# A change to a kernel

A Trainium2 kernel in Tile. Each change is traced through the code before it is run; then its result is given, and at the end why.

## The inputs

From the reference program:

~~~python
D_MODEL = 1024
BATCH = 1
SEQ = 128
DEPTH = 2
DEC_BATCH = 1
DEC_SEQ = 256
PAST_LEN = 128
GRID_W = 64
HEAD_DIM = 64
N_MOD = 9
D_FF = 2816
FFN_RES = 0.5
H_A = 8
NA_ROWS = 8
NA_COLS = 16
NA_KEY_COLS = 2 * NA_COLS
C_B = 512
CONV_W = 3
C_POOL = 512
POOL_WINDOWS = (2, 4, 8, 16)
N_POOL = 4
HQ_D = 8
HKV_D = 2
GQA_GROUP = HQ_D // HKV_D
ROPE_BASE = 10000.0
Q_BLOCK = 128
N_EVEN = (DEPTH + 1) // 2
N_ODD = DEPTH // 2
EVEN_IN = 3 * H_A * HEAD_DIM + 3 * C_B
EVEN_MIX = H_A * HEAD_DIM + C_B
ODD_IN = C_POOL + (HQ_D + 2 * HKV_D) * HEAD_DIM
ODD_MIX = C_POOL + HQ_D * HEAD_DIM
RMS_EPS = 1e-6
NEG_INF = -1e30
kernel_name = "hybrid_diffusion_prefix_trunk_step"
_drawn_inputs = setup_inputs
def setup_inputs(seed: int = 0) -> dict:
    key = jax.random.key(seed)
    ks = jax.random.split(key, 32)
    D = D_MODEL
    def nrm(k, shape, s):
        return jax.random.normal(k, shape, jnp.float32) * s
    return {
        "x_prompt": nrm(ks[0], (BATCH, SEQ, D), 1.0),
        "x_sample": nrm(ks[1], (DEC_BATCH, DEC_SEQ, D), 1.0),
        "cache_a_k": nrm(ks[2], (DEC_BATCH, N_EVEN, H_A, PAST_LEN, HEAD_DIM), 1.0),
        "cache_a_v": nrm(ks[3], (DEC_BATCH, N_EVEN, H_A, PAST_LEN, HEAD_DIM), 1.0),
        "cache_d_k": nrm(ks[4], (DEC_BATCH, N_ODD, HKV_D, PAST_LEN, HEAD_DIM), 1.0),
        "cache_d_v": nrm(ks[5], (DEC_BATCH, N_ODD, HKV_D, PAST_LEN, HEAD_DIM), 1.0),
        "c": nrm(ks[6], (DEC_BATCH, D), 1.0),
        "c_ctx": nrm(ks[7], (D,), 1.0),
        "mod_w": nrm(ks[8], (DEPTH, D, N_MOD * D), 0.5 * D ** -0.5),
        "mod_b": nrm(ks[9], (DEPTH, N_MOD * D), 0.01),
        "norm_w": 1.0 + nrm(ks[10], (DEPTH, 6, D), 0.05),
        "ffn_w1": nrm(ks[11], (DEPTH, 2, D, 2 * D_FF), D ** -0.5),
        "ffn_w2": nrm(ks[12], (DEPTH, 2, D_FF, D), D_FF ** -0.5),
        "ev_w_in": nrm(ks[13], (N_EVEN, D, EVEN_IN), D ** -0.5),
        "ev_rpb": nrm(ks[14], (N_EVEN, H_A, 2 * NA_ROWS - 1, 2 * NA_COLS - 1), 0.1),
        "ev_conv_w": nrm(ks[15], (N_EVEN, CONV_W, C_B), CONV_W ** -0.5),
        "ev_conv_b": nrm(ks[16], (N_EVEN, C_B), 0.01),
        "ev_w_out": nrm(ks[17], (N_EVEN, EVEN_MIX, D), EVEN_MIX ** -0.5),
        "od_w_in": nrm(ks[18], (N_ODD, D, ODD_IN), D ** -0.5),
        "od_pool_w": nrm(ks[19], (N_ODD, N_POOL, C_POOL // N_POOL, C_POOL // N_POOL), (C_POOL // N_POOL) ** -0.5),
        "od_pool_scale": 1.0 + nrm(ks[20], (N_ODD, C_POOL), 0.05),
        "od_q_norm": 1.0 + nrm(ks[21], (N_ODD, HEAD_DIM), 0.05),
        "od_k_norm": 1.0 + nrm(ks[22], (N_ODD, HEAD_DIM), 0.05),
        "od_w_out": nrm(ks[23], (N_ODD, ODD_MIX, D), ODD_MIX ** -0.5),
    }
def setup_inputs(seed=0):
    import zlib
    import numpy as np
    out = dict(_drawn_inputs(seed))
    spreads = {}
    factors = {'cache_a_k': 2.936,
     'cache_d_k': 5.179,
     'cache_d_v': 4.203,
     'mod_b': 2.866,
     'ev_rpb': 8.0,
     'ev_conv_b': 8.0,
     'od_pool_scale': 4.589,
     'od_q_norm': 8.0}
    for name, (base, spread) in spreads.items():
        noise = np.random.default_rng([zlib.crc32(name.encode()), seed]).standard_normal(out[name].shape)
        drawn = base * np.exp(spread * noise) if base else spread * noise
        out[name] = __import__('jax').numpy.asarray(drawn.astype(out[name].dtype))
    for name, factor in factors.items():
        out[name] = (out[name] * factor).astype(out[name].dtype)
    return out
~~~

## The kernel

This version passes the check below. Parts that the changes do not touch are left out, as marked.

~~~python
from contextlib import ExitStack, contextmanager
import numpy as np
import concourse.bacc as bacc
import concourse.bass as bass
import concourse.tile as tile
from concourse import mybir
from concourse.bass_utils import run_bass_kernel_spmd
from concourse.masks import make_identity
F32 = mybir.dt.float32
F32R = mybir.dt.float32r
BF16 = mybir.dt.bfloat16
I32 = mybir.dt.int32
# ... lines 13 to 15 left out
P = 128
D = 1024
KC = D // P
NT = 3
TOK = NT * P
NF = 22
EPS = 1e-6
RS = -0.5
# ... lines 24 to 26 left out
HALF_BUFS = 3
class Trunk:
    def __init__(self, ctx, tc, io):
        self.ctx, self.tc, self.nc, self.io = ctx, tc, tc.nc, io
        nc = self.nc
        pool = lambda name, bufs=1, **kw: ctx.enter_context(tc.tile_pool(name=name, bufs=bufs, **kw))
        self.cp = pool("const")
        self.sp = pool("small", 2)
# ... lines 35 to 60 left out
        nc.vector.tensor_scalar(self.nwT, self.nwT, RS, None, op0=ALU.mult)
        for j in range(6):
            nc.vector.tensor_scalar(self.mbT[:, j, 1, :], self.mbT[:, j, 1, :], 1.0, None, op0=ALU.add)
        self.xh = self.cp.tile([P, KC, TOK], F32R, tag="xh", name="xh")
        self.xl = self.cp.tile([P, KC, TOK], F32R, tag="xl", name="xl")
        self.gates, self.shift, self.scale = {}, {}, {}
    def name(self, s):
        self.uid += 1
        return f"{s}_{self.uid}"
    def psum(self, bank):
        return self.pp.tile([P, 512], F32, tag=f"B{bank}", name=self.name(f"psB{bank}"))
# ... lines 72 to 75 left out
        self.index = {k: i for i, k in enumerate(order)}
        assert len(self.index) == len(order)
        self.loaded = 0
        self.raw = {}
# ... lines 80 to 84 left out
        self.half_alloc = {}
        self.prepped = 0
        self.live = set()
# ... lines 88 to 97 left out
    def load_upto(self, i):
        while self.loaded <= min(i, len(self.order) - 1) and len(self.raw) < RAW_BUFS:
            src, n = self.unit_src(self.order[self.loaded])
            raw = self.wp.tile([P, 2048], F32, tag="raw", name=self.name("raw"), bufs=RAW_BUFS)
# ... lines 102 to 104 left out
    def prep(self, count, defer=False):
        nc = self.nc
        later = []
        for _ in range(count):
            if self.prepped == len(self.half_list):
                break
            ih = self.half_list[self.prepped]
            i, h = ih
            special = ih in self.half_alloc
            self.load_upto(i)
            if i not in self.raw:
                break
            if not special:
                if len(self.live) == HALF_BUFS:
                    break
                self.live.add(ih)
            raw, n = self.raw[i]
            n2 = n // 2
            src = raw[:, h * n2 : (h + 1) * n2]
            if special:
                hi, lo = self.half_alloc.pop(ih)()
            else:
                hi = self.wp.tile([P, 1024], F32R, tag="whi", name=self.name("whi"), bufs=HALF_BUFS)
                lo = self.wp.tile([P, 1024], F32R, tag="wlo", name=self.name("wlo"), bufs=HALF_BUFS)
            hi, lo = hi[:, :n2], lo[:, :n2]
            nc.scalar.copy(hi, src)
            sub = lambda lo=lo, src=src, hi=hi: nc.vector.tensor_tensor(lo, src, hi.bitcast(F32), ALU.subtract)
            if defer:
                later.append(sub)
            else:
                sub()
            self.halves[ih] = (hi, lo)
            if h == 1:
# ... lines 138 to 143 stand in the diff
        self.load_upto(self.top + RAW_BUFS - 1)
        return i
    def half(self, key, h, ahead=HALF_BUFS - 1, hold=False):
        i = self.use(key)
        if self.current is not None:
            self.live.discard(self.current)
        need = self.half_pos[(i, h)] + 1 - self.prepped
        self.prep(max(0, need))
        assert (i, h) in self.halves, (key, h)
        self.prep(max(0, self.half_pos[(i, h)] + 1 + ahead - self.prepped))
        self.current = None if hold else (i, h)
        return self.halves.pop((i, h))
    def release(self, key, h):
        self.live.discard((self.index[key], h))
    def mod_begin(self, r, bank):
        if r % 3 == 2:
            self.mod_aux = self.sp.tile([P, 512], F32, tag="maux", name=self.name("maux"), bufs=1)
            self.nc.gpsimd.dma_start(self.mod_aux, self.io["mod_aux"][r // 3])
    def mod_pe(self, key, bank):
        _, r, u = key
        i = self.use(key)
        self.load_upto(i)
        raw, _ = self.raw.pop(i)
        if u == 0:
            self.mod_begin(r, bank)
            self.mod_ps = self.psum(bank)
        for kk in range(2):
            k = 2 * u + kk
            for g in range(4):
                self.nc.tensor.matmul(
                    self.mod_ps[32 * g : 32 * g + 32, 0:256], self.csT[:, k, :],
# ... lines 175 to 180 stand in the diff
        i = self.index[key]
        def piece(kk, c):
            def run():
                if kk == c == 0:
                    self.use(key)
                    self.load_upto(i)
                    if u == 0:
                        self.mod_begin(r, bank)
                        self.mod_acc = self.cp.tile([P, 2, D], F32, tag="macc", name=self.name("macc"))
                k = 2 * u + kk
                w = self.raw[i][0][:, kk * D : (kk + 1) * D]
                acc, sc = self.mod_acc[:, c, :], self.csT[:, k, c : c + 1]
                if k == 0:
                    nc.vector.tensor_scalar(acc, w, sc, None, op0=ALU.mult)
                else:
                    nc.vector.scalar_tensor_tensor(acc, w, sc, acc, op0=ALU.mult, op1=ALU.add)
                if kk == c == 1:
                    del self.raw[i]
            return run
        def reduce():
            self.mod_ps = self.psum(bank)
            for c in range(2):
                for g in range(4):
                    nc.tensor.matmul(
# ... lines 205 to 220 stand in the diff
            res = self.mod_vec(kind)
            for j in range(2):
                src = tp[:, j * P : (j + 1) * P].rearrange("p (g c) -> p c g", c=32)[:, 0:2, :]
                dst = res.rearrange("p c (g j) -> p c g j", j=2)[:, :, :, j]
                per = lambda v: v.rearrange("p (g j) -> p g j", j=2)[:, :, j].unsqueeze(1).to_broadcast([P, 2, 4])
                nc.vector.tensor_tensor(dst, src, per(self.mbT[:, s, kind, :]), ALU.add)
                if kind == 1:
                    nc.vector.tensor_tensor(dst, dst, per(self.nwT[:, s, :]), ALU.mult)
# ... lines 229 to 235 stand in the diff
                nc.gpsimd.dma_start(scr[c], rows.rearrange("(g c) n -> g c n", c=32)[:, c, :])
            gate = self.cp.tile([P, 2, D], F32, tag="gate", name=self.name("gate"))
            nc.gpsimd.dma_start(
                gate.rearrange("p c d -> p (c d)"),
                scr.rearrange("c g n -> (c g n)").partition_broadcast(P),
            )
            self.gates[s] = gate
    def rstd_of(self, ss, n=1, ss2=None):
# ... lines 244 to 256 left out
        if n == 1:
            nc.vector.scalar_tensor_tensor(a, y, y, v, op0=ALU.mult, op1=ALU.mult)
        else:
            nc.vector.tensor_tensor(a, y, y, ALU.mult)
            nc.vector.tensor_tensor(a, a, v, ALU.mult)
        nc.vector.scalar_tensor_tensor(z, a, 3.0, y, op0=ALU.subtract, op1=ALU.mult)
        return z
# ... lines 264 to 291 stand in the diff
        def squares():
            st["ss"] = self.squares([self.x[:, t, 0:512], self.x[:, t, 512:1024]])
        def rstd():
            st["z"] = self.rstd_of(st["ss"][:, 0:1], ss2=st["ss"][:, 1:2])
        def scale():
            xn = self.cp.tile([P, D], F32, tag="xn", name=self.name("xn"))
            nc.vector.tensor_scalar(xn[:, 0:512], self.x[:, t, 0:512], st["z"], None, op0=ALU.mult)
            nc.scalar.activation(xn[:, 512:], self.x[:, t, 512:], AF.Copy, scale=st["z"])
            return xn
        return squares, rstd, scale
    def transpose_x(self, xn, banks):
        tp = [self.psum(b) for b in banks]
# ... lines 304 to 307 left out
    def evac_steps(self, t, tp, s):
        nc = self.nc
        cond = 0 if t == 0 else 1
        st = {}
        def modulate():
            st["tmp"] = [self.sp.tile([P, 4, P], F32, tag=f"xtmp{q}", name=self.name("xtmp"), bufs=1)
                         for q in range(2)]
            for c in range(4):
                nc.vector.tensor_scalar(
                    st["tmp"][0][:, c, :], tp[0][:, c * P : (c + 1) * P],
                    self.scale[s][:, cond, c : c + 1], self.shift[s][:, cond, c : c + 1],
                    op0=ALU.mult, op1=ALU.add,
                )
                k = 4 + c
                nc.scalar.activation(
# ... lines 323 to 336 stand in the diff
    def order_end(self):
        self.ordered.close()
    def mm3(self, out, ah, al, bh, bl, first, last):
        nc = self.nc
# ... lines 341 to 347 stand in the diff
        chunks = [(k, h) for k in units for h in range(2)]
        for c, al in special.items():
            self.half_alloc[(self.index[chunks[c][0]], chunks[c][1])] = al
        def emit(t, c, w, last):
            wh, wl = w
            ah, al = act(c)
            for h in range(2):
                self.mm3(
# ... lines 356 to 374 stand in the diff
                for c in tail if t else ():
                    emit(t, c, ws[c], c == tail[-1])
                for f in self.post_steps(t, acc[t], s):
                    f()
                dst = self.io["y_prompt"] if t == 0 else self.io["y_sample"][(t - 1) * P : t * P]
                nc.sync.dma_start(dst, self.x[:, t, :])
            return None
        for f in self.post_steps(0, acc[0], s):
            f()
# ... lines 384 to 431 stand in the diff
        tc, nc = self.tc, self.nc
        es = ExitStack()
# ... lines 434 to 439 stand in the diff
        big = lambda: fp.tile([P, 3 * TOK], F32R, tag="g", name=self.name("g"), bufs=14)
        groups = {}
        def g_of(f):
            j = f // 3
            if j not in groups:
                if j < 7:
                    groups[j] = (big(), big())
# ... lines 447 to 452 left out
        def gate_up(f, pg, pu, cols):
            n = cols.stop - cols.start
            gh, gl = g_of(f)
            sil = sil_tile()
            nc.scalar.activation(sil[:, :n], pg[:, :n], AF.Silu)
            gt = fp.tile([P, TOK], F32, tag="gt", name=self.name("gt"), bufs=2)
            nc.vector.tensor_tensor(gt[:, :n], pu[:, :n], sil[:, :n], ALU.mult)
            self.split(gh[:, cols], gl[:, cols], gt[:, :n])
        def mm_half(ps2, w, h, cols):
            n = cols.stop - cols.start
            for gu in range(2):
                for kk in range(4):
                    k = 4 * h + kk
                    c0 = kk * 256 + gu * P
                    self.mm3(ps2[gu][:, :n], w[0][:, c0 : c0 + P], w[1][:, c0 : c0 + P],
                             self.xh[:, k, cols], self.xl[:, k, cols], k == 0, k == KC - 1)
        if s == 0:
            for u in range(3):
                gate_up(u, banks[2 * u], banks[2 * u + 1], slice(0, TOK))
# ... lines 472 to 494 stand in the diff
                    self.mm3(pn[u][:, 0:256], self.xh[:, k, t2], self.xl[:, k, t2], ws[n][0][:, c], ws[n][1][:, c],
                             k == 0, k == KC - 1)
                if h == 1:
                    gn = sil_tile()
                    nc.scalar.activation(gn[:, 0:P], pn[u][:, 0:P], AF.Silu)
                    nc.vector.tensor_tensor(gn[:, 0:P], pn[u][:, P:256], gn[:, 0:P], ALU.mult)
# ... lines 501 to 513 stand in the diff
                    todo.append(run_t2(n))
                    self.release(units[n // 2], n % 2)
# ... lines 516 to 545 stand in the diff
        nc, io = self.nc, self.io
        with self.tc.tile_pool(name="start", bufs=1, reuse_waits="tile") as tp:
            raw0 = {}
            def load(g):
                for v in range(2):
                    raw0[g, v] = tp.tile([P, KC, 256], F32, tag=f"m0_{g}_{v}", name=f"m0_{g}_{v}")
                    nc.sync.dma_start(raw0[g, v], io["mod_first"][g, v])
# ... lines 553 to 557 left out
            for t in range(NT):
                squares, rstd, scale = self.stat_steps(t)
                squares(), rstd()
                ps = self.transpose_x(scale(), (2 * t, 2 * t + 1))
# ... lines 562 to 566 left out
            banks = [self.psum(b) for b in range(6)]
            for g in range(4):
                po = self.psum(7)
                for v in range(2):
                    ps = self.psum(6)
# ... lines 572 to 575 left out
                    rows = self.sp.tile([P, 256], F32, tag="mrow", name=self.name("mrow"), bufs=1)
# ... lines 577 to 580 left out
                    for j in range(2):
                        k = 2 * g + j
                        src = po[:, 4 * v + 2 * j : 4 * v + 2 * j + 2]
# ... lines 584 to 589 left out
                for j in range(2):
                    k = 2 * g + j
                    tmp = self.sp.tile([P, TOK], F32, tag=f"xtmp{j}", name=self.name("xtmp"), bufs=1)
# ... lines 593 to 611 left out
    def softmax(self, mp, src, n, t_scale, neg, dst=None):
# ... lines 613 to 616 left out
        self.nc.scalar.activation(p, src, AF.Exp, bias=neg, scale=t_scale, accum_out=l)
# ... lines 618 to 625 left out
        nc.vector.tensor_reduce(m, src, axis=AX.X, op=ALU.max, negate=True)
# ... lines 627 to 629 left out
    def attention_steps(self, mp, qk, kk, vstat, bias_fn, qscale, mh, ml):
# ... lines 631 to 634 left out
        for n in range(len(items) + depth):
# ... lines 636 to 638 left out
            if n < len(items):
# ... lines 640 to 654 left out
                else:
# ... lines 656 to 658 left out
                    for g in range(2):
                        src = sp[:, g * P : (g + 1) * P]
                        qs = qscale(i, g, 0) if callable(qscale) else qscale
                        probs[n].append(self.softmax(mp, src, 128, qs, self.neg_max(src, qs)))
            m = n - depth
            if m >= 0:
                i, e, t = items[m]
                tp = self.psum(5)
# ... lines 667 to 694 left out
    def mixer(self, s, p1, p2, fill, rest):
        es, ea = ExitStack(), ExitStack()
        pool = lambda e, n: e.enter_context(self.tc.tile_pool(name=f"{n}{s}", bufs=1, reuse_waits="tile"))
        op = pool(es, "mix")
        mh = op.tile([P, 8, TOK], F32R, tag="mh", name=self.name("mh"))
        ml = op.tile([P, 8, TOK], F32R, tag="ml", name=self.name("ml"))
        self.more_pool = lambda e, n: pool(e, n)
        (self.even if s == 1 else self.odd)(p1, fill, rest, pool(ea, "att"), mh, ml)
# ... lines 703 to 711 stand in the diff
        for kk in range(rows):
            k = (2 * key[1] + h) * rows + kk
            for b, (c0, c1) in enumerate(blocks):
# ... lines 715 to 721 stand in the diff
        def early(n):
            k, h = halves[n]
            ws.append(self.half(k, h, ahead=0, hold=True))
            for t in range(2):
                self.moving(ps, k, h, ws[-1], rows, width, t, blocks)
        def late():
            ps[2] = [self.psum(b) for b in banks[2]]
            for n in range(3):
# ... lines 730 to 736 stand in the diff
            for t in range(NT):
                self.moving(ps, k, h, w, rows, width, t, blocks)
        return ps
    def proj_tile(self, key, h, bank, between=None):
        wh, wl = self.half(key, h)
        ps = self.psum(bank)
# ... lines 743 to 750 left out
    def even(self, p1, fill, rest, mp, mh, ml):
        nc, io = self.nc, self.io
# ... lines 753 to 757 left out
        nc.gpsimd.dma_start(kT[:, :, 256:384], io["cache_a_kT"])
        nc.gpsimd.dma_start(cv, io["cache_a_v"])
        nc.gpsimd.dma_start(cw, io["conv"])
        qv = qz.rearrange("p (i e) q -> p i e q", e=2)
# ... lines 762 to 768 stand in the diff
        def evac_q(i, ps):
            nc.vector.tensor_scalar(qz[0:64, 2 * i, :], ps[0:64, :TOK], 0.125, None, op0=ALU.mult)
            nc.scalar.activation(qz[64:128, 2 * i + 1, :], ps[64:128, :TOK], AF.Copy, scale=0.125)
        def evac_k(i, ps):
            nc.scalar.copy(kT[:, i, 0:256], ps[:, 128:384])
            nc.vector.tensor_copy(kT[:, i, 384:512], ps[:, 0:128])
            if i == 3:
                nc.gpsimd.dma_start(io["state_a_k"], kT[:, :, 384:512])
# ... lines 777 to 799 left out
        def get_bias(i, e):
            h = 2 * i + e
            if h < 8 and h not in bias:
                bias[h] = mp.tile([P, 2, 384], F32, tag="bias", name=self.name("bias"), bufs=2)
                nc.gpsimd.dma_start(bias[h], io["rpb"][h])
# ... lines 805 to 809 left out
            lambda i, e, c: (v[:, (1, 2, 0, 0)[c], (2 * i + e) * 64 : (2 * i + e) * 64 + 64] if c != 2
                             else cv[:, (2 * i + e) * 64 : (2 * i + e) * 64 + 64]),
            get_bias, 1.0, lambda i: mh[:, i, :], lambda i: ml[:, i, :],
# ... lines 813 to 818 stand in the diff
                kind, j = EV_TILES[key[1]][h]
                step = None
                if kind in ("xb", "cg", "bg"):
                    step = lambda: next(att, None)
                    step()
                ps = self.proj_tile(key, h, n % 2, step)
                n += 1
                evac[kind](j, ps)
        for _ in att:
            pass
    def odd(self, p1, fill, rest, mp, mh, ml):
        nc, io = self.nc, self.io
# ... lines 831 to 834 left out
        pw = mp.tile([P, 4, P], F32, tag="pw", name="pw")
        psc = mp.tile([P, 4], F32, tag="psc", name="psc")
        pm = mp.tile([P, 4, 640], F32, tag="pm", name="pm")
        qkn = mp.tile([P, 4, 64], F32, tag="qkn", name="qkn")
        un = mp.tile([P, 3, 512], F32, tag="un", name="un")
        nc.gpsimd.memset(kz, 0.0)
        nc.gpsimd.dma_start(qkn.rearrange("p a d -> p (a d)"), io["qk_norm"].partition_broadcast(P))
# ... lines 842 to 861 stand in the diff
            raw = qp.tile([P, 12, 64], F32, tag="qraw", name=self.name("qraw"), bufs=2)
            nc.scalar.copy(raw[:, 0:8, :], pq.rearrange("p (h d) -> p h d", d=64))
            nc.scalar.copy(raw[:, 8:12, :], pkv[:, 0:256].rearrange("p (h d) -> p h d", d=64))
            nc.scalar.copy(v[:, t, :], raw[:, 10:12, :].rearrange("p h d -> p (h d)"))
            r10 = raw[:, 0:10, :]
            sq = qp.tile([P, 10, 64], F32, tag="sq", name=self.name("sq"), bufs=1)
            nc.scalar.activation(sq, r10, AF.Square, scale=0.125)
            ss = mp.tile([P, 10], F32, tag="ss10", name=self.name("ss10"), bufs=2)
            nc.vector.tensor_reduce(ss, sq, axis=AX.X, op=ALU.add)
            z = self.rstd_of(ss, n=10)
            qs[t] = mp.tile([P, 8], F32, tag=f"qs{t}", name=self.name("qs"))
# ... lines 873 to 875 left out
            for a, (h0, h1) in enumerate(((0, 8), (8, 10))):
# ... lines 877 to 885 left out
                for b in range(2):
                    nc.vector.tensor_tensor(wv[:, b], xv[:, 1 - b], sinE[:, b : b + 1, :].to_broadcast([P, n, 32]),
                                            ALU.mult)
                nc.vector.tensor_tensor(x, x, cosE.to_broadcast([P, n, 64]), ALU.mult)
                nc.vector.tensor_tensor(x, x, sq[:, h0:h1, :], ALU.add)
            if t == 0:
                nc.gpsimd.dma_start(io["state_d_k"], raw[:, 8:10, :].rearrange("p h d -> p (h d)"))
# ... lines 893 to 909 stand in the diff
            if n < NT:
                raws[n] = qk_finish(n)
# ... lines 912 to 915 left out
            w = self.half(k, h)
            if n == 0:
                ups[2] = [self.psum(1)]
            for t in range(NT):
                self.moving(ups, k, h, w, 2, 512, t, [(0, 512)])
        qk_transpose(2, raws[2])
        for t in range(NT):
            (nc.scalar.copy if t != 1 else nc.vector.tensor_copy)(un[:, t, :], ups[t][0])
# ... lines 924 to 930 stand in the diff
            nc.tensor.matmul(ps[:, 0:P], un[:, 0, c], pm[:, g, 0:P], start=True, stop=True)
            pl = mp.tile([P, TOK], F32, tag="pl", name=self.name("pl"), bufs=2)
            nc.scalar.copy(pl, ps[:, :TOK])
            yp = self.psum(7)
            nc.tensor.matmul(yp[:, :TOK], pw[:, g, :], pl, start=True, stop=True)
            yc = mp.tile([P, TOK], F32, tag="yc", name=self.name("yc"), bufs=1)
            nc.vector.tensor_scalar(yc, yp[:, :TOK], psc[:, g : g + 1], None, op0=ALU.mult)
            self.split(mh[:, g, :], ml[:, g, :], yc)
        att = self.attention_steps(
# ... lines 940 to 944 left out
            lambda i, e: None, lambda i, e, t: qs[t][:, 2 * i + e : 2 * i + e + 1],
            lambda i: mh[:, 4 + i, :], lambda i: ml[:, 4 + i, :],
        )
# ... lines 948 to 953 stand in the diff
    [("xb", 0), ("cg", 0)], [("bg", 0), ("xb", 1)], [("cg", 1), ("bg", 1)],
    [("xb", 2), ("cg", 2)], [("bg", 2), ("xb", 3)], [("cg", 3), ("bg", 3)],
# ... lines 956 to 968 stand in the diff
        out.insert(first + (j * (last - first)) // max(1, len(extra)) + j, e)
    return out
def plan():
    phases = []
    for s in range(6):
        l, j = divmod(s, 3)
        if j != 1:
            w = 2 * l + j // 2
            b1 = [("w1", w, f) for f in range(22)]
            b2 = [("w2", w, f) for f in range(11)]
        elif l == 0:
            b1 = [("ev_v", i) for i in range(2)] + [("ev_in", i) for i in range(10)]
            b2 = [("ev_out", i) for i in range(4)]
# ... lines 982 to 989 stand in the diff
    return phases, order
def build(ctx, tc, io):
    tr = Trunk(ctx, tc, io)
    phases, order = plan()
# ... lines 994 to 999 stand in the diff
    f = lambda a: np.ascontiguousarray(np.asarray(a))
    a = {}
    a["x_prompt"] = f(i["x_prompt"][0])
    a["x_sample"] = f(i["x_sample"][0])
    cond = np.stack([np.asarray(i["c_ctx"]), np.asarray(i["c"])[0]], axis=-1)
    a["cond"] = f(cond.reshape(KC, P, 2).transpose(1, 0, 2))
# ... lines 1006 to 1034 left out
    rows = list(range(512)) + [512 + h * 64 + d for h in heads for d in range(64)]
# ... lines 1036 to 1054 left out
    pm = np.zeros((4, P, 640), np.float32)
# ... lines 1056 to 1082 left out
    io, feed = {}, {}
    for name, arr in arrays.items():
        io[name] = nc.dram_tensor("in_" + name, arr.shape, F32, kind="ExternalInput").ap()
        feed["in_" + name] = arr
    for name, shape in OUTS.items():
        io[name] = nc.dram_tensor("out_" + name, shape, F32, kind="ExternalOutput").ap()
# ... lines 1089 to 1098 left out
~~~

## The check

Each version is built for the chip and then run in the instruction-level simulator with its race detector on. The run must end, and the outputs must be finite and agree with the reference within bounds. A version can fail by a data race, a semaphore race, a deadlock, NaN or inf, wrong values, a read of memory that it has not written, or a refusal by the build. The simulator fills memory that was never written with NaN and refuses most reads of bytes that still belong to an earlier tile. Tile gives a tile its slot at its first write; tiles of one tag take their slots in the order in which the code first writes them, while other ready work may be reordered; a deadlock over slots is found when the kernel is built.

## Change 1, to the kernel above

~~~diff
--- before.py
+++ after.py
@@ -138,6 +138,9 @@
                 del self.raw[i]
             self.prepped += 1
         return later
+    def spare_half(self):
+        t = self.cp.tile([P, 2, D], F32, tag="macc", name=self.name("macc")).bitcast(F32R)
+        return t[:, 0, :], t[:, 1, :]
     def use(self, key):
         i = self.index[key]
         self.top = max(self.top, i)
@@ -175,6 +178,11 @@
                     raw[:, kk * D + 256 * g : kk * D + 256 * (g + 1)],
                     start=(k == 0), stop=(k == KC - 1),
                 )
+    def mod_unit(self, key, bank):
+        self.mod_pe(key, bank)
+        if key[2] == 3:
+            self.mod_rows(key[1])
+            self.mod_finish(key[1], bank)
     def mod_dve(self, key, bank):
         nc = self.nc
         _, r, u = key
@@ -205,16 +213,31 @@
                         self.mod_ps[32 * g : 32 * g + 32, 0:256], self.ones[:, c, :],
                         self.mod_acc[:, c, 256 * g : 256 * (g + 1)], start=(c == 0), stop=(c == 1),
                     )
+            self.mod_rows(r)
+        def finish():
             self.mod_finish(r, bank)
-        return [piece(kk, c) for kk in range(2) for c in range(2)] + ([reduce] if u == 3 else [])
+        reduce.alone = finish.alone = True
+        return [piece(kk, c) for kk in range(2) for c in range(2)] + ([reduce, finish] if u == 3 else [])
+    def emit_pieces(self, pieces, n):
+        while n > 0 and pieces:
+            alone = hasattr(pieces[0], "alone")
+            pieces.pop(0)()
+            n -= 1
+            if alone or (pieces and hasattr(pieces[0], "alone")):
+                break
     def mod_vec(self, kind):
         return self.sp.tile([P, 2, KC], F32, tag=("shift", "scale")[kind], name=self.name("mv"))
+    def mod_rows(self, r):
+        self.mod_row = self.sp.tile([P, 256], F32, tag="mrow", name=self.name("mrow"), bufs=1)
+        if r % 3 < 2:
+            self.nc.vector.tensor_copy(self.mod_row, self.mod_ps[:, 0:256])
+        else:
+            self.nc.vector.tensor_tensor(self.mod_row, self.mod_ps[:, 0:256], self.mod_aux[:, 0:256], ALU.add)
     def mod_finish(self, r, bank):
         nc = self.nc
         s, kind = divmod(r, 3)
-        rows = self.sp.tile([P, 256], F32, tag="mrow", name=self.name("mrow"), bufs=1)
+        rows = self.mod_row
         if kind < 2:
-            nc.vector.tensor_copy(rows, self.mod_ps[:, 0:256])
             tp = self.psum(bank)
             for j in range(2):
                 nc.tensor.transpose(tp[:, j * P : (j + 1) * P], rows[:, j * P : (j + 1) * P], self.ident)
@@ -229,7 +252,6 @@
             (self.shift if kind == 0 else self.scale)[s] = res
         else:
             half = 1.0 if s in (1, 4) else 0.5
-            nc.vector.tensor_tensor(rows, self.mod_ps[:, 0:256], self.mod_aux[:, 0:256], ALU.add)
             nc.vector.scalar_tensor_tensor(rows, rows, half, self.mod_aux[:, 256:512], op0=ALU.mult, op1=ALU.mult)
             scr = self.dp.tile([2, 4, 256], F32, tag="gscr", name=self.name("gscr"), bufs=2)
             for c in range(2):
@@ -264,28 +286,38 @@
     def squares(self, srcs):
         ss = self.sp.tile([P, 2], F32, tag="ss2", name=self.name("ss2"), bufs=4)
         for h in range(2):
-            junk = self.cp.tile([P, 512], BF16, tag="junk", name=self.name("junk"))
-            self.nc.scalar.activation(junk, srcs[h], AF.Square, scale=1.0 / 32.0, accum_out=ss[:, h : h + 1])
+            self.square(srcs[h], ss[:, h : h + 1])
         return ss
+    def square(self, src, ss):
+        junk = self.cp.tile([P, 512], BF16, tag="junk", name=self.name("junk"))
+        self.nc.scalar.activation(junk, src, AF.Square, scale=1.0 / 32.0, accum_out=ss)
     def post_steps(self, t, acc, s):
+        square, gating, rstd, update = self.post_parts(t, acc, s)
+        def both():
+            square(0), square(1), gating(1), gating(0)
+        return both, rstd, update
+    def post_parts(self, t, acc, s):
         nc = self.nc
         cond = 0 if t == 0 else 1
         gate = self.gates[s]
         st = {}
         cols = [slice(0, 512), slice(512, 1024)]
-        def gating():
-            st["ss"] = self.squares(acc)
-            st["tmp"] = self.cp.tile([P, D], F32, tag="ptmp", name=self.name("ptmp"))
-            for h in (1, 0):
-                nc.vector.scalar_tensor_tensor(st["tmp"][:, cols[h]], acc[h], RS, gate[:, cond, cols[h]],
-                                               op0=ALU.mult, op1=ALU.mult)
+        def square(h):
+            if "ss" not in st:
+                st["ss"] = self.sp.tile([P, 2], F32, tag="ss2", name=self.name("ss2"), bufs=4)
+            self.square(acc[h], st["ss"][:, h : h + 1])
+        def gating(h):
+            if "tmp" not in st:
+                st["tmp"] = self.cp.tile([P, D], F32, tag="ptmp", name=self.name("ptmp"))
+            nc.vector.scalar_tensor_tensor(st["tmp"][:, cols[h]], acc[h], RS, gate[:, cond, cols[h]],
+                                           op0=ALU.mult, op1=ALU.mult)
         def rstd():
             st["z"] = self.rstd_of(st["ss"][:, 0:1], ss2=st["ss"][:, 1:2])
         def update():
             for h in range(2):
                 xs = self.x[:, t, cols[h]]
                 nc.vector.scalar_tensor_tensor(xs, st["tmp"][:, cols[h]], st["z"], xs, op0=ALU.mult, op1=ALU.add)
-        return gating, rstd, update
+        return square, gating, rstd, update
     def stat_steps(self, t):
         nc = self.nc
         st = {}
@@ -323,14 +355,15 @@
                     st["tmp"][1][:, c, :], tp[1][:, c * P : (c + 1) * P], AF.Identity,
                     bias=self.shift[s][:, cond, k : k + 1], scale=self.scale[s][:, cond, k : k + 1],
                 )
-        def split():
-            for q in range(2):
-                self.split(self.xh[:, 4 * q : 4 * q + 4, t * P : (t + 1) * P],
-                           self.xl[:, 4 * q : 4 * q + 4, t * P : (t + 1) * P], st["tmp"][q])
+        def split(*qs, defer=False):
+            return [self.split(self.xh[:, 4 * q : 4 * q + 4, t * P : (t + 1) * P],
+                               self.xl[:, 4 * q : 4 * q + 4, t * P : (t + 1) * P], st["tmp"][q], defer)
+                    for q in qs or range(2)]
         return modulate, split
-    def split(self, hi, lo, src):
+    def split(self, hi, lo, src, defer=False):
         self.nc.scalar.copy(hi, src)
-        self.nc.vector.tensor_tensor(lo, src, hi.bitcast(F32), ALU.subtract)
+        sub = lambda: self.nc.vector.tensor_tensor(lo, src, hi.bitcast(F32), ALU.subtract)
+        return sub if defer else sub()
     def order_begin(self):
         self.ordered = ExitStack()
         self.ordered.enter_context(self.tc.manual_schedule())
@@ -341,7 +374,7 @@
         nc.tensor.matmul(out, ah, bh, start=first, stop=False)
         nc.tensor.matmul(out, ah, bl, start=False, stop=False)
         nc.tensor.matmul(out, al, bh, start=False, stop=last)
-    def down(self, s, keys, nchunk, act, special, nmain):
+    def down(self, s, keys, nchunk, act, special, nmain, pieces):
         nc = self.nc
         acc = [self.acc_banks(t) for t in range(NT)]
         units = [k for k in keys if k[0] != "mod"]
@@ -356,19 +389,18 @@
                     acc[t][h], ah[:, t * P : (t + 1) * P], al[:, t * P : (t + 1) * P],
                     wh[:, h * 512 : (h + 1) * 512], wl[:, h * 512 : (h + 1) * 512], c == 0, last,
                 )
-        pieces = [f for k in keys if k[0] == "mod" for f in self.mod_dve(k, 0)]
+        pieces += [f for k in keys if k[0] == "mod" for f in self.mod_dve(k, 0)]
         for c in range(nmain):
             w = self.half(*chunks[c], ahead=4)
             for t in range(NT):
                 emit(t, c, w, False)
-            n = -(-len(pieces) // max(1, nmain - 3 - c))
-            for f in pieces[:n]:
-                f()
-            pieces = pieces[n:]
+            self.emit_pieces(pieces, -(-len(pieces) // max(1, nmain - 3 - c)))
+        while pieces:
+            self.emit_pieces(pieces, 2)
         tail = list(range(nmain, nchunk))
         ws = {}
         for c in tail:
-            ws[c] = self.half(*chunks[c], ahead=4, hold=True)
+            ws[c] = self.half(*chunks[c], ahead=min(4, nchunk - 1 - c), hold=True)
             emit(0, c, ws[c], c == tail[-1])
         if s == 5:
             for t in range(NT):
@@ -384,48 +416,50 @@
         squares, rstd, scale = self.stat_steps(0)
         squares(), rstd()
         xn = scale()
+        self.prep(1)
         for c in tail:
             emit(1, c, ws[c], c == tail[-1])
         modulate0, split0 = self.evac_steps(0, self.transpose_x(xn, (2, 3)), s + 1)
         order = [c for c in tail if c not in special] + sorted(special)
         for c in order:
             emit(2, c, ws[c], c == order[-1])
-        for c in tail:
             self.release(*chunks[c])
         gating, rstd, update = self.post_steps(1, acc[1], s)
-        gating(), modulate0(), rstd()
+        gating(), modulate0()
         later = self.prep(1, defer=True)
-        update()
+        rstd(), update()
+        squares, rstd, scale = self.stat_steps(1)
+        squares()
         for f in later:
             f()
-        squares, rstd, scale = self.stat_steps(1)
-        squares(), split0(), rstd()
+        later = split0(defer=True)
+        rstd()
         xn1 = scale()
-        def rest(early, late, fill, fill_bank):
+        for f in later:
+            f()
+        self.prep(1)
+        def rest(early, late, fill):
             modulate1, split1 = self.evac_steps(1, self.transpose_x(xn1, (4, 5)), s + 1)
+            for key in fill:
+                self.mod_unit(key, 3)
+            square, gate, rstd, update = self.post_parts(2, acc[2], s)
+            modulate1()
+            gate(1), split1(0), square(0), gate(0), split1(1), square(1)
+            rstd()
             later = self.prep(1, defer=True)
-            gating, rstd, update = self.post_steps(2, acc[2], s)
-            gating(), modulate1(), rstd()
+            update()
             for f in later:
                 f()
-            update()
-            later = self.prep(1, defer=True)
             squares, rstd, scale = self.stat_steps(2)
-            split1(), squares(), rstd()
+            squares(), rstd()
             xn2 = scale()
-            for f in later:
-                f()
-            for key in fill[:2]:
-                self.mod_pe(key, fill_bank)
             early(0)
+            finish = early(1)
             modulate2, split2 = self.evac_steps(2, self.transpose_x(xn2, (4, 5)), s + 1)
-            modulate2(), split2()
-            early(1)
+            modulate2(), split2(0), split2(1)
+            if finish:
+                finish()
             early(2)
-            for key in fill[2:]:
-                self.mod_pe(key, fill_bank)
-            if fill:
-                self.mod_finish(fill[-1][1], fill_bank)
             late()
         return rest
     def ffn(self, s, p1, p2, fill, rest):
@@ -434,6 +468,7 @@
         units = [k for k in p1 if k[0] != "mod"]
         if s == 0:
             done = 3
+            pending = []
             banks = self.start(units[:3])
             self.order_begin()
         fp = es.enter_context(tc.tile_pool(name=f"ffn{s}", bufs=1, reuse_waits="tile"))
@@ -472,23 +507,23 @@
         else:
             done = 2
             ab, t2 = slice(0, 256), slice(256, 384)
-            pab = [[self.psum(b) for b in (2 * u, 2 * u + 1)] if u == 0 else None for u in range(2)]
+            pab = [[self.psum(0), self.psum(1)], None]
             pn = {}
             ws = {}
+            pending = []
             def get(n):
                 u, h = divmod(n, 2)
                 ws[n] = self.half(units[u], h, ahead=0, hold=True)
             def run_ab(n):
                 u, h = divmod(n, 2)
                 if pab[u] is None:
-                    pab[u] = [self.psum(b) for b in (2 * u, 2 * u + 1)]
+                    pab[u] = [self.psum(b) for b in (6 * u, 6 * u + 1)]
                 mm_half(pab[u], ws[n], h, ab)
-                if h == 1:
-                    gate_up(u, *pab[u], ab)
+                return lambda: gate_up(u, *pab[u], ab)
             def run_t2(n):
                 u, h = divmod(n, 2)
                 if h == 0:
-                    pn[u] = self.psum(6 + u)
+                    pn[u] = self.psum((2, 0)[u])
                 for kk in range(4):
                     k = 4 * h + kk
                     c = slice(kk * 256, kk * 256 + 256)
@@ -501,13 +536,13 @@
                     return u, gn
                 return None
             def fold(u, gn):
-                tp = self.psum(4 + u)
+                tp = self.psum((4, 1)[u])
                 nc.tensor.transpose(tp[:, 0:P], gn[:, 0:P], self.ident)
                 gh, gl = g_of(u)
                 self.split(gh[:, t2], gl[:, t2], tp[:, 0:P])
             def early(n):
                 get(n)
-                run_ab(n)
+                return run_ab(n)
             def late():
                 todo = []
                 for n in range(3):
@@ -516,30 +551,34 @@
                     self.prep(1)
                 fold(*todo[1])
                 get(3)
-                run_ab(3)
-                last = run_t2(3)
+                run_ab(3)()
+                pending.append(run_t2(3))
                 self.release(units[1], 1)
                 self.prep(1)
-                fold(*last)
-            rest(early, late, fill, 6)
+            rest(early, late, fill)
         pieces = []
-        for key in p1[p1.index(units[done]):]:
-            if key[0] == "mod":
-                pieces += self.mod_dve(key, 7)
-                continue
-            bank = 2 * ((NF - 1 - key[2]) % 3)
+        ahead = p1[p1.index(units[done]) + 1 :]
+        for key in units[done:]:
+            on_pe = []
+            while ahead and ahead[0][0] == "mod":
+                k = ahead.pop(0)
+                if k[1] in PE_ROUNDS:
+                    on_pe.append(k)
+                else:
+                    pieces += self.mod_dve(k, 2)
+            ahead = ahead[1:]
+            bank = (0, 4, 6)[(NF - 1 - key[2]) % 3]
             ps2 = [self.psum(bank), self.psum(bank + 1)]
             for h in range(2):
                 mm_half(ps2, self.half(key, h), h, slice(0, TOK))
+                while pending:
+                    fold(*pending.pop())
                 if h == 1:
                     gate_up(key[2], *ps2, slice(0, TOK))
-                n = min(len(pieces), 2)
-                for f in pieces[:n]:
-                    f()
-                pieces = pieces[n:]
-        for f in pieces:
-            f()
-        nxt = self.down(s, p2, NF, g_of, {c: lambda: (big()[:, :1024], big()[:, :1024]) for c in range(15, 19)}, 15)
+                self.emit_pieces(pieces, 2)
+            for k in on_pe:
+                self.mod_unit(k, 3)
+        nxt = self.down(s, p2, NF, g_of, {c: lambda: (big()[:, :1024], big()[:, :1024]) for c in range(15, 20)}, 15, pieces)
         es.close()
         return nxt
     def start(self, units):
@@ -703,9 +742,9 @@
         ea.close()
         tp = pool(es, "tail")
         self.order_begin()
-        part = lambda: tp.tile([P, 1024], F32R, tag="th", name=self.name("th"), bufs=8)
+        part = lambda: tp.tile([P, 1024], F32R, tag="th", name=self.name("th"), bufs=12)
         nxt = self.down(s, p2, 8, lambda c: (mh[:, c, :], ml[:, c, :]),
-                        {c: lambda: (part(), part()) for c in range(3, 7)}, 1)
+                        {c: lambda: (part(), part()) for c in range(2, 8)}, 1, [])
         es.close()
         return nxt
     def moving(self, ps, key, h, w, rows, width, t, blocks):
@@ -715,7 +754,7 @@
                 c = slice(kk * width + c0, kk * width + c1)
                 self.mm3(ps[t][b][:, : c1 - c0], self.xh[:, k, t * P : (t + 1) * P],
                          self.xl[:, k, t * P : (t + 1) * P], w[0][:, c], w[1][:, c], k == 0, k == KC - 1)
-    def moving_first(self, keys, rows, width, blocks, banks, rest, fill, fill_bank):
+    def moving_first(self, keys, rows, width, blocks, banks, rest, fill):
         ps = [[self.psum(b) for b in banks[t]] if t < 2 else None for t in range(NT)]
         halves = [(k, h) for k in keys for h in range(2)]
         ws = []
@@ -730,7 +769,7 @@
                 self.moving(ps, *halves[n], ws[n], rows, width, 2, blocks)
                 self.release(*halves[n])
                 self.prep(1)
-        rest(early, late, fill, fill_bank)
+        rest(early, late, fill)
         self.order_end()
         for k, h in halves[3:]:
             w = self.half(k, h)
@@ -762,7 +801,7 @@
         nc.gpsimd.memset(qv[64:128, :, 0, :], 0.0)
         nc.gpsimd.memset(qv[0:64, :, 1, :], 0.0)
         units = [k for k in p1 if k[0] == "ev_v"]
-        vps = self.moving_first(units, 2, 512, [(0, 512)], [(0,), (1,), (7,)], rest, fill, 6)
+        vps = self.moving_first(units, 2, 512, [(0, 512)], [(0,), (1,), (7,)], rest, fill)
         for t in range(NT):
             (nc.vector.tensor_copy if t != 1 else nc.scalar.copy)(v[:, t, :], vps[t][0])
         nc.gpsimd.dma_start(io["state_a_v"], v[:, 0, :])
@@ -813,6 +852,8 @@
         )
         n = 0
         for key in p1:
+            if key[0] == "mod":
+                self.mod_unit(key, 3 if key[1] in PE_ROUNDS else 7)
             if key[0] != "ev_in":
                 continue
             for h in range(2):
@@ -842,20 +883,17 @@
         nc.gpsimd.dma_start(kz[0:64, 0, 256:384], io["cache_d_kT"][0:64])
         nc.gpsimd.dma_start(kz[64:128, 1, 256:384], io["cache_d_kT"][64:128])
         nc.gpsimd.dma_start(cv, io["cache_d_v"])
-        nc.gpsimd.dma_start(pm, io["pool_m"])
-        nc.gpsimd.dma_start(pw, io["pool_w"])
-        nc.gpsimd.dma_start(psc, io["pool_scale"])
         eq = ExitStack()
         qp = self.more_pool(eq, "qk")
         rope = qp.tile([P, 2, 2, 64], F32, tag="rope", name="rope")
         nc.gpsimd.dma_start(rope, io["rope"])
         tabs = mp.tile([P, 2, 2, 2, 64], F32, tag="tabs", name="tabs")
+        units = [k for k in p1 if k[0] == "od_qkv"]
+        acc = self.moving_first(units, 1, 768, [(0, 512), (512, 768)], [(0, 1), (6, 7), (4, 5)], rest, fill)
         for a in range(2):
             for b in range(2):
                 nc.vector.tensor_tensor(tabs[:, a, :, b, :], rope[:, :, b, :],
                                         qkn[:, 2 * a + b : 2 * a + b + 1, :].to_broadcast([P, 2, 64]), ALU.mult)
-        units = [k for k in p1 if k[0] == "od_qkv"]
-        acc = self.moving_first(units, 1, 768, [(0, 512), (512, 768)], [(0, 1), (2, 3), (6, 7)], rest, fill, 6)
         qs = {}
         def qk_finish(t):
             pq, pkv = acc[t]
@@ -893,17 +931,23 @@
                 nc.gpsimd.dma_start(io["state_d_v"], v[:, 0, :])
             return raw
         def qk_transpose(t, raw):
-            tp = self.psum((0, 2, 6)[t])
+            tp = self.psum((0, 6, 4)[t])
             for i in range(4):
                 nc.tensor.transpose(tp[:, i * P : (i + 1) * P],
                                     raw[:, 2 * i : 2 * i + 2, :].rearrange("p h d -> p (h d)"), self.ident)
             nc.scalar.copy(qT[:, :, t * P : (t + 1) * P], tp.rearrange("p (i q) -> p i q", i=4))
-            tk = self.psum((1, 3, 7)[t])
+            tk = self.psum((1, 7, 5)[t])
             nc.tensor.transpose(tk[:, 0:P], raw[:, 8:10, :].rearrange("p h d -> p (h d)"), self.ident)
             c0 = 384 if t == 0 else (t - 1) * P
             nc.vector.tensor_copy(kz[0:64, 0, c0 : c0 + P], tk[0:64, 0:P])
             nc.vector.tensor_copy(kz[64:128, 1, c0 : c0 + P], tk[64:128, 0:P])
-        ups = [[self.psum(4)], [self.psum(5)], None]
+        nc.gpsimd.dma_start(pm, io["pool_m"])
+        nc.gpsimd.dma_start(pw, io["pool_w"])
+        nc.gpsimd.dma_start(psc, io["pool_scale"])
+        mods = [k for k in p1 if k[0] == "mod"]
+        while mods[0][1] in PE_ROUNDS:
+            self.mod_unit(mods.pop(0), 3)
+        ups = [[self.psum(2)], [self.psum(3)], None]
         uc = [(k, h) for k in p1 if k[0] == "od_uc" for h in range(2)]
         raws = {}
         for n, (k, h) in enumerate(uc):
@@ -924,7 +968,7 @@
         eq.close()
         mp = self.more_pool(eq, "soft")
         def pooling(g):
-            ps = self.psum(g % 2)
+            ps = self.psum(0)
             c = slice(g * P, (g + 1) * P)
             nc.tensor.matmul(ps[:, P:TOK], un[:, 1, c], pm[:, g, P:384], start=True, stop=False)
             nc.tensor.matmul(ps[:, P:TOK], un[:, 2, c], pm[:, g, 384:640], start=False, stop=True)
@@ -948,6 +992,8 @@
         for n, _ in enumerate(att):
             if n % 2 == 0 and n // 2 < 4:
                 pooling(n // 2)
+            if n % 2 == 1 and mods:
+                self.mod_unit(mods.pop(0), 1)
         eq.close()
 EV_TILES = [
     [("q", 0), ("q", 1)], [("q", 2), ("q", 3)], [("k", 0), ("k", 1)], [("k", 2), ("k", 3)],
@@ -956,13 +1002,15 @@
 ]
 EV_COL = {"q": 0, "k": 4, "bg": 12, "cg": 16, "xb": 20}
 MOD_PLAN = [
-    ([(0, 2), (1, 0), (1, 1), (2, 0)], [(2, 1)], []),
-    ([], [], [(1, 2)]),
-    ([(3, 0), (3, 1), (4, 1)], [], [(2, 2)]),
-    ([(3, 2), (5, 0), (5, 1)], [], [(4, 0)]),
-    ([], [], [(4, 2)]),
-    ([], [], [(5, 2)]),
+    ([(0, 2), (1, 0), (1, 1), (2, 0)], 12, None),
+    ([(2, 1)], 4, (1, 2)),
+    ([(3, 0), (3, 1)], 8, (2, 2)),
+    ([(4, 0), (4, 1)], 8, (3, 2)),
+    ([(5, 0), (5, 1)], 8, (4, 2)),
+    ([], 0, (5, 2)),
 ]
+FILL = 3
+PE_ROUNDS = {3 * p[2][0] + p[2][1] for p in MOD_PLAN if p[2]}
 def spread(base, extra, first, last):
     out = list(base)
     for j, e in enumerate(extra):
@@ -982,8 +1030,13 @@
         else:
             b1 = [("od_qkv", i) for i in range(4)] + [("od_uc", i) for i in range(2)]
             b2 = [("od_out", i) for i in range(4)]
-        e1, e2, fill = [[("mod", 3 * a + b, u) for a, b in rs for u in range(4)] for rs in MOD_PLAN[s]]
-        phases.append((spread(b1, e1, 4, len(b1)), spread(b2, e2, 0, 6), fill))
+        rounds, n1, fill = MOD_PLAN[s]
+        ext = [("mod", 3 * a + b, u) for a, b in rounds for u in range(4)]
+        fill = [("mod", 3 * fill[0] + fill[1], u) for u in range(4)] if fill else []
+        b1 = spread(b1, ext[:n1], (4, 6, 6, 6, 6, 6)[s], len(b1))
+        for n, k in enumerate(fill[FILL:]):
+            b1.insert(((0, 3, 0, 0, 3, 0)[s] or 3) + 2 * n, k)
+        phases.append((b1, spread(b2, ext[n1:], 0, 6), fill[:FILL]))
     order = []
     for s, (p1, p2, fill) in enumerate(phases):
         order += p1[:2] + fill + p1[2:] + p2
@@ -994,6 +1047,8 @@
     tr.start_stream(order)
     rest = None
     for s, (p1, p2, fill) in enumerate(phases):
+        if s:
+            tr.half_alloc[tr.index[p1[0]], 1] = tr.spare_half
         rest = (tr.mixer if s % 3 == 1 else tr.ffn)(s, p1, p2, fill, rest)
     tr.order_end()
 def host_arrays(i):
~~~

### Trace

1. The diff, hunk by hunk.
- `spare_half`: a `macc` tile (const pool) viewed as F32R.
- `mod_unit`, `mod_rows`, a `finish` piece and `emit_pieces`: `mod_ps`, `mod_row`, tag `mrow`.
- `square`, `post_parts`: tags `junk`, `ss2`, `ptmp`.
- `split` gains q and defer: `xtmp`, `xh`, `xl`.
- `down`: a carried `pieces` list, `ahead=min(4, nchunk-1-c)`, release inside the t=2 loop, a reordered tail and `rest`.
- `ffn`: pab banks (0,1),(6,7), pn banks 2 and 0, fold banks 4 and 1, main banks (0,1),(4,5),(6,7), mod banks 2 and 3, specials 15..19.
- `mixer`: `th` bufs 12, specials 2..7.
- `moving_first`, `even`, `odd`: banks, mod units, later DMAs and `tabs`.
- `MOD_PLAN`, `plan`: new placement. `build`: `half_alloc` entries.

2. Is `spare_half` ever reached, and does it collide with `macc`? `build` sets the entry at the start of iteration s, for `p1[0]` of phase s. In `down` of phase s-1 the tail has prepped to its last chunk (in an ffn chunk 21, at c=17, ahead 4). The following `self.prep(1)` takes (p1[0],0) and `later = self.prep(1, defer=True)` takes (p1[0],1). Both run before iteration s, so the entry arrives too late and is never popped. That half gets an ordinary `whi`/`wlo` slot.

3. Does the count of three slots then hold? After an ffn, before the first `prep(1)`, live is {20,21}; it becomes 3 with (n0,0). The t=2 loop releases 20 and 21 first, leaving 1; (n0,1) makes 2 and (n1,0) makes 3. In `rest`, `later = self.prep(1, defer=True)` meets `len(self.live) == HALF_BUFS` and returns an empty list. `early(0..2)` need exactly those three halves, and all are in `halves`. `late` releases one and preps one, so `get(3)` finds (n1,1). The missed special costs overlap only.

4. Specials in `ffn`: five chunks times two `big()` tiles is 10, tag `g` has 14. Chunks 15 and 16 are prepped at c=12 (live held 14 back until then), 17 at c=13, 18 at c=14, 19 at c=15. Slots needed: 4, 6, 8, 10. Groups 0..3 (f 0..11) are dead before c=12, giving 8; group 4 dies at c=14, giving 10 by c=15. No wait points forward. Chunks 20 and 21 use `whi`.

5. Mixer specials start at 2. Could chunk 2 be prepped before `down` registers it? The last p1 half preps ahead 2: at most chunks 0 and 1 (both in `even`, live = 3). Chunk 2 is still unprepped, so it gets `part()`. Six chunks take 12 tiles, bufs=12. Bytes per partition: mh+ml = 2*8*384*4 = 24576, `th` = 12*4096 = 49152, sum 73728. The ffn pool holds 14*4608 = 64512, the group-7 pair (lines left out, 2*1536 if one chunk wide) 3072, `gt` 3072 and at least one 1536-byte sil tile, at least 72192. The two peaks are within 1536 bytes, or equal with two sil tiles, whose bufs are in the left-out lines. The attention pool, which shares the place of `tail`, is larger than small too, but cannot be totalled.

6. Leftover pieces would carry bank 2 into `down`, where accumulators seem to hold banks 2..7 (`acc_banks` is left out). Under the manual order that would be a deadlock. Do any remain? s=0: 12 mods, mod j lands in iteration floor(1.5j): 0,1,3,4,6,7,9,10,12,13,15,16 of 19. Each brings 4 pieces, emitted 2 per half. The fourth of a round adds reduce and finish; in iteration 4 the four pieces go, in 5 reduce then finish. The last round ends in iteration 17. s=2 and 3: mods at 6+3j in the spread, taken in iterations 3,5,...,17 of 20; the last reduce and finish fall in iteration 18. s=5 has none. So `pieces` is empty on entering `down`.

7. `down` of s=0: p2 mods make 18 pieces on bank 0. Per chunk: 2 for c=0..5 (12), then 1 each; the sixteenth at c=9, reduce at c=10, finish at c=11. All precede the tail. The raw of mod unit 3 is held from its load to c=9, where it stands beside at most two unit raws; the old 17-piece pace held it to c=10.

8. `self.mod_ps` is one attribute. Can a DVE round land between the fill's third and fourth units? Fill unit 3 is inserted at p1 index 3. In ffn `ahead` starts at p1[3:], so `on_pe` runs in the first iteration, while DVE rounds begin in iteration 3. In `even` it precedes round 7, whose units start later. In `odd`, `while mods[0][1] in PE_ROUNDS` pops round 14, then stops at 15, so the list is not exhausted. `mod_row` likewise has no other round between reduce and finish.

9. Who holds bank 3 between fill units and unit 3? `modulate0` has read bank 3 before `rest`. ffn then uses 0,1,6,7,2,4,5; its first main unit is key 2, 19%3=1, bank 4. `odd` uses (0,1),(6,7),(4,5), and `ups` takes bank 3 only after the while loop. `even` uses 0,1,7 and its attention starts at the `xb` tiles, after the mod unit. Closed.

10. ffn opening banks: pab[1] on (6,7) is first written in `early(2)`, after `gate(0)` and `gate(1)` read acc[2]. pn[1] on bank 0 follows `finish()`, which evacuates pab[0]. The last fold on bank 1 runs in key 2's first half, before key 3 takes (0,1) and before any new `sil_tile()`. `early(1)` returns the h=1 lambda; the mixer's returns None, guarded by `if finish`.

11. Deferred halves: `later = split0(defer=True)` reads `xtmp` and runs before `modulate1` rewrites it. `qs or range(2)` with `split1(0)` has qs=(0,), truthy, so only q=0. The deferred `prep` sub reads a raw tile; no load is traced between. `square(0)` and `square(1)` both fill `ss` before `rstd`. `ptmp` for t=2 follows t=1's `update()`.

12. Needed vectors: (1,0),(1,1),(2,0) in phase 0; (2,1) in phase 1, before its `down`; (3,*) in 2; (4,*) in 3; (5,*) in 4; gates in their own phase. `gate` has one buffer: gate s+1 is finished at unit 3, after `rest` has traced acc[2]'s gating with gate s. Two `shift` and `scale` slots cover s and s+1.

13. `odd`: 8 mods need 8 odd attention steps. `even` supplies two steps for each of 12 tiles over the same `attention_steps`, which suggests about 24, but the item list is left out. Bank 1 for these is free once `un` has copied `ups[2]` and `kz` the `tk` of t=0, and pooling moved to bank 0. Whether attention's hidden tags touch bank 1 or 7 is left out; pooling's own uses of 0, 1 and 7 in the earlier code point to 2..6. `tabs` is still written before `qk_finish`, and `pm`, `pw`, `psc` before pooling.

14. Weighing: no certain fault was met. The riskiest new access is the carried bank-2 piece list into `down`, closed by the counts of step 6 through `self.emit_pieces(pieces, 2)` twice per unit; next come the ten special slots, closed by group 4's death at c=14. The residue is hidden lines: attention banks, space, step count. The forecast is that the version passes.

Verdict before the run: it passes the check (chance of passing: 82 in 100).

### Result

The version passed the check.

## Why change 1 passed

A near version deadlocked:

~~~text
DeadlockException: Deadlock detected!
Tile raw_865_4770 (needed by I-4771, InstDMACopy from kernel.py::102) is waiting for a slot of tag 'raw' of pool 'weights' (bufs=4); all of that tag's slots are held by raw_804_4408, raw_825_4470, raw_853_4686, raw_859_4750.
Tile psB5_854_4712 (needed by I-4713, InstMatmult from kernel.py::540) is waiting for a slot of tag 'B5' of pool 'psum' (bufs=1); all of that tag's slots are held by psB5_852_4685.
If the tiles on a line above must be live at the same time, raise bufs= for their tag or give some of them another tag.
  line 1144, in kernel: with tile.TileContext(nc) as tc, ExitStack() as ctx:
~~~

From that version to this one:

~~~diff
--- before.py
+++ after.py
@@ -537,5 +537,5 @@
                 return None
             def fold(u, gn):
-                tp = self.psum(4 + u)
+                tp = self.psum((4, 1)[u])
                 nc.tensor.transpose(tp[:, 0:P], gn[:, 0:P], self.ident)
                 gh, gl = g_of(u)
~~~

The place most easily broken is the postponed fold. `late()` now ends with `pending.append(run_t2(3))`, and `fold(*pending.pop())` runs inside the main loop, after the first `mm_half` of key 2. For key 2, `(0, 4, 6)[(NF - 1 - key[2]) % 3]` gives 19 % 3 = 1, so `ps2` occupies banks 4 and 5 and stays live until the second half and `gate_up`.

With `self.psum(4 + u)`, u=1 asks for bank 5 between those halves. The message fits: `psB5_854_4712` waits for tag `B5` (bufs=1), held by `psB5_852_4685`, likely `ps2[1]` of key 2. Its release comes only after second-half matmuls that stand behind the fold. The `raw` line is likely a consequence of the same stall.

`(4, 1)[u]` takes bank 1 instead. `finish()` has evacuated `pab[0]` from banks 0 and 1, `pn[1]` is on bank 0, and key 3, with 18 % 3 = 0, first takes banks 0 and 1 after the fold.

The kernel before the change could use bank 5: `fold(*last)` ran inside `late()`, before any main unit, and key 2 then used banks 2 and 3.

The deciding rule, one slot per bank tag and a build-time deadlock when its holder is released only by later ordered work, comes from the message and the code.

The trace in hindsight. The forecast was right. Step 10 decided it: "The last fold on bank 1 runs in key 2's first half, before key 3 takes (0,1)", with `finish()` evacuating `pab[0]`. It did not say why bank 5 would fail, and step 14 ranked the piece list and the ten special slots as riskier.

Recounts agree: 18 pieces ending at c=11, slots 4, 6, 8, 10, and 73728 against at least 72192 bytes.

Steps 5, 6, 9 and 13 rested partly on left-out lines (the attention pool, `acc_banks`, attention banks and item count), and step 7's "at most two unit raws" was not derived. The pass settles the space and deadlock doubts for the simulator; nothing about a chip was run.

To carry over. When a step using a single-buffer PSUM tag is postponed into a loop under a manual schedule, check its bank against every accumulator still open at the new position, using that iteration's bank formula.
